# A change to a kernel

A Trainium2 kernel in Tile. Each change is traced through the code before it is run; then its result is given, and at the end why.

## The inputs

From the reference program:

~~~python
D_MODEL = 1024
BATCH = 1
SEQ = 256
DEPTH = 2
EPS = 1e-6
HEAD_DIM = 64
ATTN_Q_HEADS = 8
ATTN_KV_HEADS = 2
ATTN_GROUP = ATTN_Q_HEADS // ATTN_KV_HEADS
ATTN_WIDTH = ATTN_Q_HEADS * HEAD_DIM
KV_WIDTH = ATTN_KV_HEADS * HEAD_DIM
WINDOW = 128
ATTN_BLOCK = WINDOW
ROPE_THETA = 10000.0
SSM_HEADS = 8
SSM_HEAD_DIM = 64
SSM_WIDTH = SSM_HEADS * SSM_HEAD_DIM
SSM_GROUPS = 2
SSM_HEADS_PER_GROUP = SSM_HEADS // SSM_GROUPS
SSM_STATE = 128
CONV_WIDTH = 4
CONV_CH = SSM_WIDTH + 2 * SSM_GROUPS * SSM_STATE
CHUNK = 128
MIX_WIDTH = ATTN_WIDTH + SSM_WIDTH
IN_WIDTH = ATTN_WIDTH + 2 * KV_WIDTH + SSM_WIDTH + CONV_CH + SSM_HEADS
IN_SPLITS = [ATTN_WIDTH,
             ATTN_WIDTH + KV_WIDTH,
             ATTN_WIDTH + 2 * KV_WIDTH,
             ATTN_WIDTH + 2 * KV_WIDTH + SSM_WIDTH,
             ATTN_WIDTH + 2 * KV_WIDTH + SSM_WIDTH + CONV_CH]
FFN_DIM = 2816
N_EXPERTS = 8
TOP_K = 2
EXPERT_DIM = 3584
MOE_BLOCK = 256
N_DENSE = (DEPTH + 1) // 2
~~~

The reference program's inputs, by name, type and shape:

~~~text
x: float32 [1, 256, 1024]
c: float32 [1, 1024]
positions: int32 [1, 256]
ada_w: float32 [2, 1024, 6144]
ada_b: float32 [2, 6144]
norm_mix_g: float32 [2, 1024]
norm_ffn_g: float32 [2, 1024]
w_in: float32 [2, 1024, 2312]
w_out: float32 [2, 1024, 1024]
attn_sinks: float32 [2, 8]
conv_w: float32 [2, 4, 1024]
conv_b: float32 [2, 1024]
dt_bias: float32 [2, 8]
a_log: float32 [2, 8]
d_skip: float32 [2, 8]
ssm_norm_g: float32 [2, 512]
ffn_w_gate: float32 [1, 1024, 2816]
ffn_w_up: float32 [1, 1024, 2816]
ffn_w_down: float32 [1, 2816, 1024]
router_w: float32 [1, 1024, 8]
moe_w_gate: float32 [1, 8, 1024, 3584]
moe_w_up: float32 [1, 8, 1024, 3584]
moe_w_down: float32 [1, 8, 3584, 1024]
final_norm_g: float32 [1024]
~~~

## The kernel

This version passes the check below. Parts that the changes do not touch are left out, as marked.

~~~python
import numpy as np
from contextlib import ExitStack
import concourse.bass as bass
import concourse.tile as tile
from concourse import mybir
F32 = mybir.dt.float32
F32R = mybir.dt.float32r
I32 = mybir.dt.int32
U32 = mybir.dt.uint32
AF = mybir.ActivationFunctionType
OP = mybir.AluOpType
AX = mybir.AxisListType
P = 128
D = 1024
KT = D // P
T = 256
# ... lines 17 to 19 left out
FFN = 2816
# ... lines 21 to 24 left out
RAW = 2080
# ... lines 26 to 40 left out
class Weight:
# ... lines 42 to 47 left out
    def hi(self, k, a=0, b=None):
        return self._at(0, k)[:, a:b]
    def lo(self, k, a=0, b=None):
        return self._at(1, k)[:, a:b]
class Stream:
# ... lines 53 to 57 left out
        self.tiles = {}
# ... lines 59 to 70 left out
            t = self.raw_pool.tile([P, RAW], F32, name="raw")
# ... lines 72 to 79 left out
    def _split(self):
# ... lines 81 to 92 left out
        hi = self.split_pool.tile([P, RAW // 2], F32R, name="hi")
        lo = self.split_pool.tile([P, RAW // 2], F32R, name="lo")
        nc.scalar.activation(hi[:, :h], t[:, a:a + h], AF.Copy)
        nc.vector.tensor_tensor(lo[:, :h], t[:, a:a + h], hi[:, :h].bitcast(F32), op=OP.subtract)
        self.parts[j].append((hi, lo))
# ... lines 98 to 103 left out
    def prime(self, n=LOOK):
        while self.split_count < self.used_count + n and self._split():
            pass
    def take(self, tag, nk):
        j = self.next
        u = self.units[j]
        assert u["kind"] == "w" and u["tag"] == tag, (u["tag"], tag)
        self.next += 1
        while j not in self.parts or len(self.parts[j]) < 2:
            assert self._split()
        return Weight(self.parts.pop(j), nk, u["n"] // nk)
    def used(self):
        self.used_count += 1
        self.prime()
    def take_raw(self, tag):
        j = self.next
        u = self.units[j]
        assert u["kind"] == "raw" and u["tag"] == tag, (u["tag"], tag)
# ... lines 122 to 126 left out
def trunk(ctx, tc, x, c, positions, ada_w, ada_b, norm_mix_g, norm_ffn_g, w_in, w_out, attn_sinks,
# ... lines 128 to 130 left out
    V, A, G, PE = nc.vector, nc.scalar, nc.gpsimd, nc.tensor
    const = ctx.enter_context(tc.tile_pool(name="const", bufs=1))
    raw_pool = ctx.enter_context(tc.tile_pool(name="raws", bufs=RAW_BUFS))
    split_pool = ctx.enter_context(tc.tile_pool(name="splits", bufs=SPLIT_BUFS))
    act = ctx.enter_context(tc.tile_pool(name="act", bufs=1))
    psum = ctx.enter_context(tc.tile_pool(name="psum", bufs=1, space=bass.MemoryType.PSUM))
    def ps(tag):
        return psum.tile([P, 512], F32, name="ps_" + tag, tag=tag, bufs={"w": 3, "m": 3, "d": 1, "a": 1}[tag])
    def bcast_rows(src, n, off=0):
        return bass.AP(tensor=src.tensor, offset=src.offset + off, ap=[[0, P], [1, n]])
    units = []
    def add_w(tag, loads, n):
        units.append(dict(kind="w", tag=tag, loads=loads, n=n))
    def add_cols(tag, w2d, c0, width):
        for kh in range(2):
            src = w2d[kh * 512:(kh + 1) * 512, c0:c0 + width].rearrange("(k p) f -> p k f", p=P)
            add_w(tag, [(0, 4 * width, src)], 4 * width)
    def add_rows(tag, w2d, r0, nrow):
        src = w2d[r0:r0 + nrow * P, :].rearrange("(k p) f -> p k f", p=P)
        add_w(tag, [(0, nrow * D, src)], nrow * D)
# ... lines 151 to 157 stand in the diff
            if width == 256:
                src = w_in[l, :, c0:c0 + width].rearrange("(k p) f -> p k f", p=P)
                out_.append(lambda s=src, t=tag: add_w((t, l), [(0, 8 * 256, s)], 8 * 256))
            else:
                for kh in range(2):
                    src = w_in[l, kh * 512:(kh + 1) * 512, c0:c0 + width].rearrange("(k p) f -> p k f", p=P)
                    out_.append(lambda s=src, t=tag, w=width: add_w((t, l), [(0, 4 * w, s)], 4 * w))
        return out_
    FCH = [(i * 512, min(512, FFN - i * 512)) for i in range((FFN + 511) // 512)]
    def ffn_units():
        out_ = []
        for ci, (c0, w) in enumerate(FCH):
            for half in range(0, w, 256):
                for wt, tag in ((ffn_w_gate[0], "g"), (ffn_w_up[0], "u")):
                    src = wt[:, c0 + half:c0 + half + 256].rearrange("(k p) f -> p k f", p=P)
                    out_.append(lambda s=src, t=tag: add_w((t, "ffn"), [(0, 2048, s)], 2048))
                src = ffn_w_down[0, c0 + half:c0 + half + 256, :].rearrange("(k p) f -> p k f", p=P)
                out_.append(lambda s=src: add_w(("d", "ffn"), [(0, 2048, s)], 2048))
        return out_
# ... lines 177 to 187 stand in the diff
        f()
    for k in range(KT):
        add_ada(0, 1, k)
    for k2 in range(4):
        add_ada_half(0, 0, k2)
    wo_units(0)
# ... lines 194 to 199 left out
    for i, f in enumerate(ffn_units()):
# ... lines 201 to 207 left out
    def add_down(e, ch):
        for hf in range(2):
            add_rows(("d", e), moe_w_down[0, e], ch * 512 + hf * 256, 2)
    pend_d = None
    for e in range(NE):
        for ch in range(7):
# ... lines 214 to 219 left out
    S = Stream(nc, raw_pool, split_pool, units)
    xtok = act.tile([P, 2, D], F32, name="xtok", tag="A8")
    for b in range(2):
        nc.sync.dma_start(xtok[:, b, :], x[0, b * P:(b + 1) * P, :])
    rows1 = act.tile([P, P], F32, name="rows1", tag="sq", bufs=3)
    rows2 = act.tile([P, P], F32, name="rows2", tag="sq", bufs=3)
    o = 0
    col = {}
    for nm, t, n in (("nmg", norm_mix_g, 16), ("nfg", norm_ffn_g, 16), ("ng", ssm_norm_g, 8),
                     ("cb", conv_b, 16), ("cw", conv_w, 64), ("fg", final_norm_g, 8)):
        src = bass.AP(tensor=t.tensor, offset=t.offset, ap=[[P, n], [1, P]])
        nc.scalar.dma_start(rows1[o:o + n, :], src)
        col[nm] = o
# ... lines 233 to 235 left out
    S.pump()
    small = const.tile([P, 4, DEPTH * 8], F32)
    for i, t in enumerate((attn_sinks, dt_bias, a_log, d_skip)):
# ... lines 239 to 250 left out
    ident = const.tile([P, P], F32)
    V.tensor_scalar(ident, jp, 0.0, None, op0=OP.is_equal)
    tri = const.tile([P, P], F32)
    V.tensor_scalar(tri, jp, 0.0, None, op0=OP.is_ge)
    before = const.tile([P, P], F32)
    V.tensor_scalar(before, jp, 0.0, None, op0=OP.is_gt)
# ... lines 257 to 274 left out
    vt = const.tile([P, P], F32)
# ... lines 276 to 286 left out
    xT = const.tile([P, KT, T], F32)
# ... lines 288 to 322 left out
    V.tensor_tensor(rwl, rw, rwh.bitcast(F32), op=OP.subtract)
# ... lines 324 to 337 left out
    def ada_late(l, g, k):
        j, t = S.take_raw(("ada", l, g, k))
        if k == 0:
            ada_acc[g] = act.tile([P, 2048], F32, name="adacc", tag=("A8", "B8", "xbc")[g])
# ... lines 342 to 344 left out
        S.release(j)
# ... lines 346 to 350 left out
    def ada_out(l, g, p):
        r = act.tile([P, 512], F32, name="adar", tag="adar")
        A.activation(r, p, AF.Copy)
        p2 = ps("a")
        for i in range(4):
            PE.transpose(p2[:, i * P:(i + 1) * P], r[:, i * P:(i + 1) * P], ident)
# ... lines 357 to 359 left out
    def ada_half(l, part, k2):
        j, t = S.take_raw(("adah", l, part, k2))
# ... lines 362 to 364 left out
        for k in range(2):
            kk = k2 * 2 + k
            for i in range(2):
                q = k * 2 + i
                PE.matmul(p[32 * q:32 * q + 32, :], ct[:, kk:kk + 1].to_broadcast([P, 32]),
                          t[:, k * D + i * 512:k * D + (i + 1) * 512], start=(k2 == 0), stop=(k2 == 3))
        S.release(j)
        if k2 == 3:
            r = act.tile([P, 512], F32, name="adar", tag="adar")
            A.activation(r, p, AF.Copy)
            p2 = ps("a")
            for i in range(4):
                PE.transpose(p2[:, i * P:(i + 1) * P], r[:, i * P:(i + 1) * P], ident)
# ... lines 378 to 382 left out
    def mod(l, i):
        return modT[l][:, i * 8:(i + 1) * 8]
    def rsqrt(ss, scale, n, tag):
        v = act.tile([P, 2 * n], F32, name="rs_v", tag="rs_v")
        vh = v[:, n:2 * n]
        ti = act.tile([P, n], I32, name="rs_i", tag="rs_i")
        y = act.tile([P, n], I32, name="rs_y" + tag, tag="rs_y" + tag)
        t = act.tile([P, n], F32, name="rs_t", tag="rs_t")
        V.tensor_scalar(v[:, 0:n], ss, scale, EPS, op0=OP.mult, op1=OP.add)
        V.tensor_scalar(vh, ss, -0.5 * scale, -0.5 * EPS, op0=OP.mult, op1=OP.add)
        V.tensor_scalar(ti, v[:, 0:n].bitcast(I32), 1, None, op0=OP.logical_shift_right)
# ... lines 394 to 405 stand in the diff
            self.p = None
        def add(self, k):
            if self.p is None:
                self.p = ps("m")
            sq = act.tile([P, T], F32, name="sq", tag="sq", bufs=3)
            A.activation(sq, xT[:, k, :], AF.Square)
            i = k % 4
            PE.matmul(self.p[32 * i:32 * i + 32, 0:T], ones[:, 0:32], sq, start=(k < 4), stop=(k >= 4))
        def rstd(self):
            part = act.tile([P, T], F32, name="npart", tag="kT")
            A.activation(part, self.p[:, 0:T], AF.Copy)
# ... lines 417 to 419 left out
            return rsqrt(p2[:, 0:2], 1.0 / D, 2, "n")
        def rstd_bc(self):
            y = self.rstd()
            p3 = ps("m")
            for b in range(2):
                PE.matmul(p3[:, b * P:(b + 1) * P], y[:, b:b + 1].to_broadcast([P, P]), ident, start=True, stop=True)
            return p3[:, 0:T]
    def make_amp(l, which):
        amp = act.tile([P, KT], F32, name="amp", tag="amp", bufs=2)
        g = vt[:, col["nmg" if which == 0 else "nfg"] + l * 8:][:, 0:8]
        V.scalar_tensor_tensor(amp, mod(l, 3 * which + 1), 1.0, g, op0=OP.add, op1=OP.mult)
        return amp
    def modulate(norm, l, which, amp, full=None):
        r = norm.rstd_bc()
        hi = act.tile([P, KT, T], F32R, name="act_hi", tag="act_hi")
        lo = act.tile([P, KT, T], F32R, name="act_lo", tag="act_lo")
        sh = mod(l, 3 * which)
        for k in range(KT):
            t = act.tile([P, T], F32, name="nt", tag="sq", bufs=3)
            V.scalar_tensor_tensor(t, xT[:, k, :], amp[:, k:k + 1], r, op0=OP.mult, op1=OP.mult)
            A.activation(hi[:, k, :], t, AF.Identity, bias=sh[:, k:k + 1])
            if full is not None:
                V.tensor_scalar(full[:, k, :], t, sh[:, k:k + 1], None, op0=OP.add)
            V.scalar_tensor_tensor(lo[:, k, :], t, sh[:, k:k + 1], hi[:, k, :].bitcast(F32), op0=OP.add, op1=OP.subtract)
        return hi, lo
    def mm3(o_, s_hi, s_lo, m_hi, m_lo, start, stop):
        PE.matmul(o_, s_hi, m_hi, start=start, stop=False, skip_group_check=True)
        PE.matmul(o_, s_hi, m_lo, start=False, stop=False, skip_group_check=True)
        PE.matmul(o_, s_lo, m_hi, start=False, stop=stop, skip_group_check=True)
    chains = []
    def spawn(gen):
        chains.append([gen, 0])
    def tick(n=1):
        for _ in range(n):
            for ch in list(chains):
                if ch[1] > 0:
                    ch[1] -= 1
                    continue
                try:
                    w_ = next(ch[0])
                    ch[1] = (w_ or 1) - 1
                except StopIteration:
                    chains.remove(ch)
    def drain():
        while chains:
            tick()
    def feat_tile(l, h, tag, width, extra):
        hi, lo = h
        b0, b1 = ps("w"), ps("w")
        bx = ps("m") if extra else None
        for kh in range(2):
            w = S.take((tag, l), 4)
            for hf in range(2):
                if extra:
                    for k in (2 * hf, 2 * hf + 1):
                        kk_ = kh * 4 + k
                        mm3(bx[0:8, 0:T], w.hi(k, 512, 520), w.lo(k, 512, 520), hi[:, kk_, :], lo[:, kk_, :],
                            kk_ == 0, kk_ == KT - 1)
                for i in range(4):
                    b = (b0, b1)[i // 2][:, (i % 2) * T:(i % 2 + 1) * T]
                    for k in (2 * hf, 2 * hf + 1):
                        kk_ = kh * 4 + k
                        mm3(b, w.hi(k, i * P, (i + 1) * P), w.lo(k, i * P, (i + 1) * P), hi[:, kk_, :], lo[:, kk_, :],
                            kk_ == 0 and i % 2 == 0, kk_ == KT - 1)
                    if i == 1:
                        tick()
                S.used()
                tick()
        return b0, b1, bx
    def tok_tile(l, h, tag, width):
        hi, lo = h
        bs = [ps("w"), ps("w")]
        nk = 2048 // width
        for kh in range(KT // nk):
            w = S.take((tag, l), nk)
            for hf in range(2):
                for b in range(2):
                    for k in range(hf * nk // 2, (hf + 1) * nk // 2):
                        kk_ = kh * nk + k
                        mm3(bs[b][:, 0:width], hi[:, kk_, b * P:(b + 1) * P], lo[:, kk_, b * P:(b + 1) * P],
                            w.hi(k), w.lo(k), kk_ == 0, kk_ == KT - 1)
                    if b == 0:
                        tick()
                S.used()
                tick()
        return bs
    def hv(t):
        return t.rearrange("p (h d) -> p h d", h=8)
    def per_head(t):
        return t[:, :, None].to_broadcast([P, 8, 64])
    def mixer(l, h):
        xbc = act.tile([P, 8, T], F32, name="xbc", tag="xbc")
        zy = act.tile([P, 2, 2, 512], F32, name="zy", tag="B8")
# ... lines 513 to 522 stand in the diff
        acs = act.tile([P, 16], F32, name="acs", tag="acs")
        nacs = act.tile([P, 16], F32, name="nacs", tag="nacs")
        eac = act.tile([P, 16], F32, name="eac", tag="eac")
        dtr = act.tile([8, T], F32, name="dtr", tag="kT")
# ... lines 527 to 533 stand in the diff
            n = nh * 64
            m1 = act.tile([P, 512], F32, name="rm1", tag="rm", bufs=2)
            m2 = act.tile([P, 512], F32, name="rm2", tag="rm", bufs=2)
            sv = src.rearrange("p (h d) -> p h d", d=64)
            m1v = m1[:, 0:n].rearrange("p (h d) -> p h d", d=64)
            m2v = m2[:, 0:n].rearrange("p (h d) -> p h d", d=64)
            V.tensor_tensor(m1v, sv, cs2[:, 0, b, :][:, None, :].to_broadcast([P, nh, 64]), op=OP.mult)
            for a_, b_ in ((0, 32), (32, 0)):
                sn = cs2[:, 1, b, a_:a_ + 32][:, None, :].to_broadcast([P, nh, 32])
                V.tensor_tensor(m2v[:, :, a_:a_ + 32], sv[:, :, b_:b_ + 32], sn, op=OP.mult)
            if nh == 8:
                dv_, a_, b_ = (t.rearrange(f, g=2, d=64) for t, f in ((dst, "p (i g d) -> p g i d"),
                                                                     (m1[:, 0:n], "p (g i d) -> p g i d"),
                                                                     (m2[:, 0:n], "p (g i d) -> p g i d")))
# ... lines 548 to 560 stand in the diff
            yield 1
            late["kT"] = act.tile([P, T], F32, name="kT", tag="kT")
            A.activation(late["kT"], p[:, 0:T], AF.Copy)
            ready.add("k")
        def attn_unit(n, g, hf):
            kT = late["kT"]
            nk = T if n else P
            nh = 2 if n else 4
            sm = act.tile([P, 512], F32, name="sm", tag="sm", bufs=4)
            smv = sm.rearrange("p (a b) -> p a b", a=nh)
            bk = ps("m")
            bkv = bk.rearrange("p (a b) -> p a b", a=nh)
            PE.matmul(bk, identb, (amask2 if n else amask4).rearrange("p a b -> p (a b)"), start=True, stop=False,
                      skip_group_check=True)
            for j in range(nh):
                i = hf * 2 + j if n else j
# ... lines 577 to 579 left out
            st = act.tile([P, 4, 4], F32, name="st", tag="st", bufs=3)
            mx, es, rs, rd = (st[:, i_, 0:nh] for i_ in range(4))
            h0 = l * 8 + g * 4 + (hf * 2 if n else 0)
            skv = sink_bc[:, h0:h0 + nh]
            V.tensor_reduce(mx, bkv, axis=AX.X, op=OP.max)
            V.scalar_tensor_tensor(mx, mx, 0.125, skv, op0=OP.mult, op1=OP.max)
            V.tensor_tensor(es, skv, mx, op=OP.subtract)
            V.tensor_scalar(mx, mx, -1.0, None, op0=OP.mult)
            yield 1
            A.activation(es, es, AF.Exp)
            for j in range(nh):
                A.activation(smv[:, j, :], bkv[:, j, :], AF.Exp, bias=mx[:, j:j + 1], scale=0.125, accum_out=rs[:, j:j + 1])
            yield 1
            V.tensor_tensor(rs, rs, es, op=OP.add)
# ... lines 594 to 599 stand in the diff
                for j in range(nh):
                    o_ = (kb * nh + j) * P
                    PE.transpose(p_[:, o_:o_ + P], smv[:, j, kb * P:(kb + 1) * P], ident)
            yield 1
            pt = act.tile([P, nb, nh, P], F32, name="pt", tag="pt", bufs=2)
            A.activation(pt.rearrange("p a b t -> p (a b t)"), p_, AF.Copy)
            yield 1
            av = ps("m")
            for j in range(nh):
                o_ = av[64 * (j % 2):64 * (j % 2) + 64, (j // 2) * P:(j // 2 + 1) * P]
                for kb in range(nb):
                    PE.matmul(o_, vtok[:, kb, g * 64:(g + 1) * 64], pt[:, kb, j, :], start=(kb == 0), stop=(kb == nb - 1))
            yield 1
            m0 = g * 2 + (hf if n else 0)
            A.activation(mix[:, m0:m0 + nh // 2, n * P:(n + 1) * P],
# ... lines 615 to 640 stand in the diff
                ci = base + i
                cw = [vt[:, col["cw"] + (l * 4 + j) * 8 + ci:][:, 0:1] for j in range(4)]
                cb = vt[:, col["cb"] + l * 8 + ci:][:, 0:1]
                acc = xbc[:, ci, :]
                A.activation(acc, src, AF.Identity, scale=cw[3], bias=cb)
                for s_ in (1, 2, 3):
                    V.scalar_tensor_tensor(acc[:, s_:], src[:, :T - s_], cw[3 - s_], acc[:, s_:], op0=OP.mult, op1=OP.add)
                yield 1
            A.activation(xbc[:, base:base + 4, :], xbc[:, base:base + 4, :], AF.Silu)
        mts = {}
        mixed = []
        ready = set()
        def wait_for(*keys):
            while not all(k in ready for k in keys):
                yield 1
        def bc_chain(b0, b1, bx):
            v_, e_, u_, s_, q_, _ = (dv[:, i, :] for i in range(6))
            A.activation(dtr, bx[0:8, 0:T], AF.Copy)
            yield 1
            dt_ps = ps("m")
            for b in range(2):
                PE.transpose(dt_ps[:, b * 8:(b + 1) * 8], dtr[:, b * P:(b + 1) * P], ident[0:8, 0:8])
# ... lines 663 to 667 left out
            yield from conv(b0, b1, 4)
# ... lines 669 to 684 left out
            ready.add("dt")
# ... lines 686 to 693 left out
            A.activation(cbm.rearrange("p i t -> p (i t)"), cb_ps, AF.Copy)
# ... lines 695 to 700 left out
            for g in range(2):
                PE.transpose(bt_ps[:, g * P:(g + 1) * P], xbc[:, 4 + g, 0:P], ident)
            yield 1
            A.activation(btok.rearrange("p g n -> p (g n)"), bt_ps[:, 0:2 * P], AF.Copy)
            A.activation(eac[:, 8:16], acs[:, 8:16], AF.Exp)
            yield 1
            for ch in range(2):
                for g in range(2):
                    spawn(decay(ch, g))
                    yield 3
        def decay(ch, g):
            bc = ps("m")
            PE.matmul(bc, identb, dmask4.rearrange("p a b -> p (a b)"), start=True, stop=False, skip_group_check=True)
            for h4 in range(4):
                hh = ch * 8 + g * 4 + h4
                PE.matmul(bc[:, h4 * P:(h4 + 1) * P], dta[:, hh:hh + 1].to_broadcast([P, P]), tri, start=False, stop=True,
                          skip_group_check=True)
            yield 1
            mt = act.tile([P, 4, P], F32, name="mt", tag="mt" if ch == 0 else "sm", bufs=2 if ch == 0 else 4)
            mts[ch, g] = mt
            for h4 in range(4):
                hh = ch * 8 + g * 4 + h4
                A.activation(mt[:, h4, :], bc[:, h4 * P:(h4 + 1) * P], AF.Exp, bias=nacs[:, hh:hh + 1])
            if ch == 0:
                ec = eac[:, g * 4:g * 4 + 4]
                V.tensor_tensor(ec, bc.rearrange("p (h t) -> p h t", h=4)[:, :, P - 1], acs[:, g * 4:g * 4 + 4], op=OP.subtract)
                A.activation(ec, ec, AF.Exp)
            yield 1
            G.tensor_tensor(mt, mt, cbm[:, ch * 2 + g, :][:, None, :].to_broadcast([P, 4, P]), op=OP.mult)
            ready.add(("decay", ch, g))
        def x_chain(b0, b1):
# ... lines 732 to 738 stand in the diff
                    PE.transpose(p[:, i * P:(i + 1) * P], xbc[:, i, b * P:(b + 1) * P], ident)
                yield 1
                V.tensor_tensor(hv(xd[:, b, :]), hv(p), per_head(dt[:, b * 8:(b + 1) * 8]), op=OP.mult)
                V.tensor_tensor(hv(xs[:, b, :]), hv(p), per_head(dsk_bc[:, hcols]), op=OP.mult)
                if b == 0:
                    yield from wait_for(("decay", 0, 0), ("decay", 0, 1))
                    G.tensor_tensor(hv(xdd), hv(xd[:, 0, :]), per_head(eac[:, 0:8]), op=OP.mult)
            ready.add("xt")
            yield from wait_for(("decay", 0, 0), ("decay", 0, 1))
            yield 1
            st_ps = ps("m")
            for g in range(2):
                PE.matmul(st_ps[:, g * 256:(g + 1) * 256], btok[:, g, :], xdd[:, g * 256:(g + 1) * 256], start=True, stop=True)
            yield 1
            A.activation(hp, st_ps, AF.Copy)
            for ch in range(2):
                y = yv[:, ch, :]
                yield from wait_for(("decay", ch, 0), ("decay", ch, 1))
# ... lines 757 to 762 left out
                    for g in range(2):
                        PE.matmul(yoff[:, g * 256:(g + 1) * 256], xbc[:, 6 + g, P:T], hp[:, g * 256:(g + 1) * 256],
                                  start=True, stop=True)
                yield 1
                V.tensor_tensor(y, yd, xs[:, ch, :], op=OP.add)
                if ch == 1:
# ... lines 769 to 849 stand in the diff
        dn = [ps("w"), ps("w"), ps("w"), ps("d")]
        nh = FFN // 256
        count = [0]
        def filler():
            count[0] += 1
            for _ in range(ada_at[count[0] - 1]):
                fill.pop(0)()
        def proj(tag, i):
            b = ps("m")
            w = S.take((tag, "ffn"), 8)
            for hf in range(2):
                for m_ in range(2):
                    for k in range(4 * hf, 4 * hf + 4):
                        mm3(b[:, m_ * T:(m_ + 1) * T], w.hi(k, m_ * P, (m_ + 1) * P), w.lo(k, m_ * P, (m_ + 1) * P),
                            hi[:, k, :], lo[:, k, :], k == 0 and m_ == 0, k == KT - 1)
                S.used()
            filler()
            return b
        def down(i, hh, hl):
            w = S.take(("d", "ffn"), 2)
            for k in range(2):
                for m_ in range(8):
                    mm3(dn[m_ // 2][:, (m_ % 2) * T:(m_ % 2 + 1) * T], w.hi(k, m_ * P, (m_ + 1) * P),
                        w.lo(k, m_ * P, (m_ + 1) * P), hh[:, k, :], hl[:, k, :],
                        i == 0 and k == 0 and m_ % 2 == 0, i == nh - 1 and k == 1)
                S.used()
            filler()
        for i in range(nh):
            g = proj("g", i)
            u = proj("u", i)
            sg = act.tile([P, 512], F32, name="sg", tag="rm", bufs=2)
            A.activation(sg, g, AF.Silu)
            V.tensor_tensor(sg, sg, u, op=OP.mult)
            hh = act.tile([P, 2, T], F32R, name="hh", tag="mt", bufs=2)
            hl = act.tile([P, 2, T], F32R, name="hl", tag="pt", bufs=2)
            sgv = sg.rearrange("p (a b) -> p a b", a=2)
            A.activation(hh, sgv, AF.Copy)
            V.tensor_tensor(hl, sgv, hh.bitcast(F32), op=OP.subtract)
            down(i, hh, hl)
        assert not fill
# ... lines 890 to 897 left out
    def overflow_expert(e, ecol, slot, gfull, htok_h, htok_l):
# ... lines 899 to 904 left out
        for b in range(2):
            V.scalar_tensor_tensor(junk, slot[:, b, :], 1.0, sel, op0=OP.mult, op1=OP.mult, accum_out=so[:, b:b + 1])
            V.tensor_copy(mvo[:, b, 0:1], tok1[:, b:b + 1])
            V.scalar_tensor_tensor(junk, gfull[:, b, :], 1.0, sel, op0=OP.mult, op1=OP.mult, accum_out=mvo[:, b, 1:2])
            V.tensor_scalar(so[:, b:b + 1], so[:, b:b + 1], -float(CAP), None, op0=OP.add)
            V.tensor_scalar(oh[:, b, :], iota_t[:, 0:P], so[:, b:b + 1], None, op0=OP.is_equal)
        V.tensor_scalar(ecol, ecol, 1.0, None, op0=OP.add)
        p_ = ps("m")
        for b in range(2):
            PE.matmul(p_[:, 0:2], oh[:, b, :], mvo[:, b, :], start=(b == 0), stop=(b == 1))
        info = act.tile([P, 2], F32, name="oinfo", tag="oinfo")
        V.tensor_copy(info, p_[:, 0:2])
        xg = act.tile([P, KT, P], F32, name="oxg", tag="act_hi")
        for k in range(KT):
            p_ = ps("m")
            n = 0
            for src in (htok_h, htok_l):
                for b in range(2):
                    PE.matmul(p_[:, 0:P], src[:, b, k * P:(k + 1) * P].bitcast(F32), oh[:, b, :], start=(n == 0), stop=(n == 3))
                    n += 1
            V.tensor_copy(xg[:, k, :], p_[:, 0:P])
        def load(w, r0, c0):
            t = act.tile([P, 512], F32, name="ow", tag="rm", bufs=2)
            nc.sync.dma_start(t, w[0, bass.ds(e, 1), r0:r0 + P, c0:c0 + 512].rearrange("e p f -> p (e f)"))
            return t
        y = (ps("d"), ps("a"))
        for ch in range(7):
            gu = []
            for w in (moe_w_gate, moe_w_up):
# ... lines 934 to 936 left out
                gu.append(b)
            sg = act.tile([P, 512], F32, name="osg", tag="mt", bufs=2)
            A.activation(sg, gu[0], AF.Silu)
            V.tensor_tensor(sg, sg, gu[1], op=OP.mult)
            p_ = ps("m")
            for j in range(4):
                PE.transpose(p_[:, j * P:(j + 1) * P], sg[:, j * P:(j + 1) * P], ident)
            ht = act.tile([P, 512], F32, name="oht_", tag="pt", bufs=2)
            V.tensor_copy(ht, p_)
            for j in range(4):
# ... lines 947 to 961 stand in the diff
        lg = ps("m")
        n = 0
        for k in range(KT):
            for a_, b_ in ((rwh, hi), (rwh, lo), (rwl, hi), (rwl, lo)):
                PE.matmul(lg[0:8, 0:T], a_[:, k, :], b_[:, k, :], start=(n == 0), stop=(n == 4 * KT - 1))
# ... lines 967 to 970 left out
        for b in range(2):
            PE.transpose(lt[:, b * 8:(b + 1) * 8], lgs[:, b * P:(b + 1) * P], ident[0:8, 0:8])
# ... lines 973 to 976 left out
        slot = act.tile([P, 2, NE], F32, name="slot", tag="slot")
        for b in range(2):
            mx = act.tile([P, 8], F32, name="mx8", tag="mx8", bufs=2)
            ix = act.tile([P, 8], U32, name="ix8", tag="ix8", bufs=2)
            fx = act.tile([P, 2], F32, name="fx", tag="fx", bufs=2)
            gg = act.tile([P, 4], F32, name="gg", tag="gg", bufs=2)
            oh = act.tile([P, 2, NE], F32, name="oh8", tag="oh8", bufs=2)
# ... lines 984 to 986 left out
            V.tensor_tensor(gg[:, 0:1], mx[:, 1:2], mx[:, 0:1], op=OP.subtract)
# ... lines 988 to 1008 left out
        htok_h = act.tile([P, 2, D], F32R, name="htok_h", tag="A8")
        htok_l = act.tile([P, 2, D], F32R, name="htok_l", tag="B8")
        for b in range(2):
            for hf in range(2):
                p_ = ps("w")
                for k in range(4):
                    PE.transpose(p_[:, k * P:(k + 1) * P], hfull[:, hf * 4 + k, b * P:(b + 1) * P], ident)
# ... lines 1016 to 1023 left out
        def onehot(e):
# ... lines 1025 to 1028 left out
            p_ = ps("m")
# ... lines 1030 to 1037 left out
        def gather(oh):
            n_ = 0
            for src, dst in ((htok_h, xgh), (htok_l, xgl)):
                for k2 in range(4):
                    p_ = ps("m")
# ... lines 1043 to 1057 left out
        def proj(tag, e, b):
            q = e % 2
            for kh in range(2):
                w = S.take((tag, e), 4)
                for k in range(4):
                    kk_ = kh * 4 + k
# ... lines 1064 to 1067 left out
        def transp(sg):
            p_ = ps("m")
# ... lines 1070 to 1086 left out
        def combine(e, y):
            gcol = inf[:, e, 1:2]
            yh, yl = [], []
            for n_ in range(2):
                yh.append(act.tile([P, 512], F32R, name="yh", tag="sm", bufs=4))
                yl.append(act.tile([P, 512], F32R, name="yl", tag="sm", bufs=4))
                A.activation(yh[n_], y[n_], AF.Copy, scale=gcol)
                V.scalar_tensor_tensor(yl[n_], y[n_], gcol, yh[n_].bitcast(F32), op0=OP.mult, op1=OP.subtract)
            oht = act.tile([P, T], F32R, name="oht", tag="kr")
# ... lines 1096 to 1098 left out
            def piece(m2):
                p_ = ps("m")
                for k in range(2):
                    m_ = m2 * 2 + k
                    c0 = m_ % 4 * P
                    PE.matmul(p_[:, k * T:(k + 1) * T], yh[m_ // 4][:, c0:c0 + P], oht, start=True, stop=False)
                    PE.matmul(p_[:, k * T:(k + 1) * T], yl[m_ // 4][:, c0:c0 + P], oht, start=False, stop=True)
                for k in range(2):
                    m_ = m2 * 2 + k
# ... lines 1108 to 1115 left out
        for e in range(NE):
            for ch in range(7):
# ... lines 1118 to 1126 left out
                A.activation(sg, g, AF.Silu)
# ... lines 1128 to 1138 left out
        while pend:
# ... lines 1140 to 1143 left out
    norm = Norm()
    for k in range(KT):
        norm.add(k)
# ... lines 1147 to 1149 left out
    h = modulate(norm, 0, 0, amp)
    m = mixer(0, h)
    for k in range(KT):
        ada_step(0, 1, k)
        tick()
    for k2 in range(4):
        ada_half(0, 0, k2)
        tick()
    norm = Norm()
    out_proj(0, m, norm)
    amp = make_amp(0, 1)
    h = modulate(norm, 0, 1, amp)
# ... lines 1162 to 1164 left out
    norm = Norm()
    for m_ in range(8):
        V.scalar_tensor_tensor(xT[:, m_, :], dn[m_ // 2][:, (m_ % 2) * T:(m_ % 2 + 1) * T], mod(0, 5)[:, m_:m_ + 1],
                               xT[:, m_, :], op0=OP.mult, op1=OP.add)
        norm.add(m_)
    amp = make_amp(1, 0)
    h = modulate(norm, 1, 0, amp)
    m = mixer(1, h)
    norm = Norm()
    out_proj(1, m, norm)
    amp = make_amp(1, 1)
    hfull = act.tile([P, KT, T], F32, name="hfull", tag="xbc")
    h = modulate(norm, 1, 1, amp, full=hfull)
    last = moe(h, hfull)
    norm = Norm()
    for m2, f in enumerate(last):
# ... lines 1181 to 1187 stand in the diff
    for b in range(2):
        for hf in range(2):
            p_ = ps("w")
            for k in range(4):
                PE.transpose(p_[:, k * P:(k + 1) * P], xT[:, hf * 4 + k, b * P:(b + 1) * P], ident)
            sl = slice(hf * 512, (hf + 1) * 512)
            V.scalar_tensor_tensor(ot[:, b, sl], p_, rt[:, b:b + 1], fgb[:, sl], op0=OP.mult, op1=OP.mult)
            nc.sync.dma_start(out[0, b * P:(b + 1) * P, sl], ot[:, b, sl])
_INS = ["x", "c", "positions", "ada_w", "ada_b", "norm_mix_g", "norm_ffn_g", "w_in", "w_out", "attn_sinks", "conv_w",
# ... lines 1197 to 1200 left out
def kernel(**inputs):
    import concourse.bacc as bacc
    from concourse.bass_utils import run_bass_kernel_spmd
    nc = bacc.Bacc("TRN2", target_bir_lowering=False, num_devices=1)
    arrays, args = {}, []
    for name in _INS:
        a = np.ascontiguousarray(inputs[name])
        arrays["in_" + name] = a
        args.append(nc.dram_tensor("in_" + name, a.shape, mybir.dt.from_np(a.dtype), kind="ExternalInput").ap())
    f = inv_freq_table()
    arrays["in_inv_freq"] = f
    args.append(nc.dram_tensor("in_inv_freq", f.shape, mybir.dt.from_np(f.dtype), kind="ExternalInput").ap())
    args.append(nc.dram_tensor("out_0", (1, T, D), F32, kind="ExternalOutput").ap())
# ... lines 1214 to 1217 left out
~~~

## The check

Each version is built for the chip and then run in the instruction-level simulator with its race detector on. The run must end, and the outputs must be finite and agree with the reference within bounds. A version can fail by a data race, a semaphore race, a deadlock, NaN or inf, wrong values, a read of memory that it has not written, or a refusal by the build. The simulator fills memory that was never written with NaN and refuses most reads of bytes that still belong to an earlier tile. Tile gives a tile its slot at its first write; tiles of one tag take their slots in the order in which the code first writes them, while other ready work may be reordered; a deadlock over slots is found when the kernel is built. The race detector takes semaphore waits and drains, with what follows from them, as order. Queue order serves between TensorE's matmuls and transposes, except in the row-tile case below; on another engine it does not order a compute instruction's write after an earlier compute instruction's read, whatever the distance. It also counts as data races, when nothing orders them, two engines on one PSUM bank and 32-partition quadrant, reads included; two matmuls from different row tiles of one tiling mode into one bank and quadrant; and two Pool instructions in which different Q7 cores both read or both write the same 16 partitions, the cores being counted from each operand's start partition. A wait on an engine's compute instruction covers its earlier compute instructions. Most reads of SBUF or PSUM bytes last written under another tensor's name are refused, padding included.

## Change 1, to the kernel above

~~~diff
--- before.py
+++ after.py
@@ -151,7 +151,7 @@
     def add_ada(l, g, k):
         units.append(dict(kind="raw", tag=("ada", l, g, k), n=2048,
                           loads=[(0, 2048, ada_w[l, k * P:(k + 1) * P, g * 2048:(g + 1) * 2048])]))
-    WIN = [("bc", 1792, 520), ("x", 1280, 512), ("kvz", 512, 512), ("z1", 1024, 256), ("q", 0, 512)]
+    WIN = [("bc", 1792, 520), ("x", 1280, 512), ("q", 0, 512), ("kv", 512, 256), ("z0", 768, 256), ("z1", 1024, 256)]
     def win_units(l):
         out_ = []
         for tag, c0, width in WIN:
@@ -177,11 +177,10 @@
     def add_ada_half(l, part, k2):
         src = ada_w[l, k2 * 2 * P:(k2 + 1) * 2 * P, 4096 + part * D:4096 + (part + 1) * D].rearrange("(k p) f -> p k f", p=P)
         units.append(dict(kind="raw", tag=("adah", l, part, k2), n=2048, loads=[(0, 2048, src)]))
+    WO_ORDER = (2, 3, 0, 1)
     def wo_units(l):
-        for kh in (1, 0):
-            for c0 in (0, 512):
-                src = w_out[l, kh * 512:(kh + 1) * 512, c0:c0 + 512].rearrange("(k p) f -> p k f", p=P)
-                add_w(("wo", l), [(0, 2048, src)], 2048)
+        for kp in WO_ORDER:
+            add_rows(("wo", l), w_out[l], kp * 256, 2)
     for k in range(KT):
         add_ada(0, 0, k)
     for f in win_units(0):
@@ -394,12 +393,9 @@
         V.tensor_scalar(y, ti, -1.0, float(0x5F3759DF), op0=OP.mult, op1=OP.add)
         yf = y.bitcast(F32)
         for _ in range(3):
-            for c_ in range(n):
-                yc = yf[:, c_:c_ + 1]
-                V.scalar_tensor_tensor(t[:, c_:c_ + 1], yc, vh[:, c_:c_ + 1], yc, op0=OP.mult, op1=OP.mult)
-            for c_ in range(n):
-                yc = yf[:, c_:c_ + 1]
-                V.scalar_tensor_tensor(yc, t[:, c_:c_ + 1], 1.5, yc, op0=OP.add, op1=OP.mult)
+            V.tensor_tensor(t, yf, yf, op=OP.mult)
+            V.tensor_tensor(t, t, vh, op=OP.mult)
+            V.scalar_tensor_tensor(yf, t, 1.5, yf, op0=OP.add, op1=OP.mult)
         return yf
     class Norm:
         def __init__(self):
@@ -513,10 +509,10 @@
         zs, yv = zy[:, 0], zy[:, 1]
         xx = act.tile([P, 2, 2, 512], F32, name="xx", tag="A8")
         xs, xd = xx[:, 0], xx[:, 1]
+        mix = xs.rearrange("p b (a t) -> p (b a) t", t=T)
         vtok = act.tile([P, 2, P], F32, name="vtok", tag="vtok")
         kr = act.tile([P, 2, P], F32, name="kr", tag="kr")
         qT = xbc[:, 0:4, :]
-        mix = act.tile([P, 4, T], F32, name="mix", tag="mix")
         hcols = slice(l * 8, (l + 1) * 8)
         dv = act.tile([P, 6, 16], F32, name="dv", tag="dv")
         dta = act.tile([P, 16], F32, name="dta", tag="dta")
@@ -527,7 +523,7 @@
         late = {}
         cbm = act.tile([P, 4, P], F32, name="cbm", tag="cbm")
         btok = act.tile([P, 2, P], F32, name="btok", tag="btok")
-        gs = act.tile([P, 4], F32, name="gs", tag="gs")
+        gs = act.tile([P, 2, 2], F32, name="gs", tag="gs")
         hp = act.tile([P, 512], F32, name="hp", tag="hp")
         dt = dv[:, 5, :]
         def rope(src, nh, b, dst):
@@ -548,13 +544,12 @@
                 V.tensor_tensor(dv_, a_, b_, op=OP.add)
             else:
                 V.tensor_tensor(dst, m1[:, 0:n], m2[:, 0:n], op=OP.add)
-        units_a = ((1, 0, 0), (1, 1, 0), (1, 0, 1), (1, 1, 1), (0, 0, 0), (0, 1, 0))
+        units_a = ((1, 0, 0), (1, 0, 1), (0, 0, 0), (1, 1, 0), (1, 1, 1), (0, 1, 0))
         def k_chain(bs):
             for b in range(2):
                 rope(bs[b][:, 0:P], 2, b, kr[:, b, :])
                 A.activation(vtok[:, b, :], bs[b][:, P:2 * P], AF.Copy)
-                A.activation(zs[:, b, 0:256], bs[b][:, 256:512], AF.Silu)
-            yield 3
+            yield 1
             p = ps("m")
             for b in range(2):
                 PE.transpose(p[:, b * P:(b + 1) * P], kr[:, b, :], ident)
@@ -594,6 +589,7 @@
             V.reciprocal(rd, rs)
             V.tensor_tensor(smv, smv, rd[:, :, None].to_broadcast([P, nh, nk]), op=OP.mult)
             yield 1
+            yield from wait_for("y")
             p_ = ps("m")
             nb = 2 if n else 1
             for kb in range(nb):
@@ -615,26 +611,31 @@
                          av[:, 0:nh // 2 * P].rearrange("p (i t) -> p i t", t=P), AF.Copy)
             ready.add(("attn", n, g, hf))
         def q_chain(bsq):
+            qrs = {}
+            for b in (1, 0):
+                qrs[b] = act.tile([P, 512], F32, name="qr", tag="qr", bufs=2)
+                rope(bsq[b], 8, b, qrs[b])
+                yield 1
             yield from wait_for("xt")
             for b in (1, 0):
-                qr = act.tile([P, 512], F32, name="qr", tag="qr")
-                rope(bsq[b], 8, b, qr)
-                yield 2
                 p = ps("m")
                 for i in range(4):
-                    PE.transpose(p[:, i * P:(i + 1) * P], qr[:, i * P:(i + 1) * P], ident)
+                    PE.transpose(p[:, i * P:(i + 1) * P], qrs[b][:, i * P:(i + 1) * P], ident)
                 yield 1
                 A.activation(qT[:, :, b * P:(b + 1) * P], p.rearrange("p (i t) -> p i t", i=4), AF.Copy)
-                if b == 1:
-                    yield from wait_for("k")
-                    spawn(attn_unit(1, 0, 0))
-                    yield 2
-                    spawn(attn_unit(1, 1, 0))
-                    yield 1
-            yield 1
-            for u in units_a[2:]:
+            yield from wait_for("k")
+            for i, u in enumerate(units_a):
+                if i == 2:
+                    yield from wait_for("y")
                 spawn(attn_unit(*u))
                 yield 2
+        def mix_chain(g):
+            yield from wait_for("win", *(("attn",) + u for u in units_a if u[1] == g))
+            mhi, mlo = mixed
+            i = 2 * g
+            A.activation(mhi[:, i:i + 2, :], mix[:, i:i + 2, :], AF.Copy)
+            V.tensor_tensor(mlo[:, i:i + 2, :], mix[:, i:i + 2, :], mhi[:, i:i + 2, :].bitcast(F32), op=OP.subtract)
+            ready.add(("mix", g))
         def conv(b0, b1, base):
             for i in range(4):
                 src = (b0, b1)[i // 2][:, (i % 2) * T:(i % 2 + 1) * T]
@@ -732,7 +733,7 @@
             yield from conv(b0, b1, 0)
             yield 1
             yield from wait_for("dt")
-            xdd = act.tile([P, 512], F32, name="xdd", tag="rm", bufs=2)
+            xdd = act.tile([P, 512], F32, name="xdd", tag="xdd")
             for b in range(2):
                 p = ps("m")
                 for i in range(4):
@@ -769,81 +770,76 @@
                     t_ = act.tile([P, 512], F32, name="yo", tag="rm", bufs=2)
                     V.tensor_tensor(hv(t_), hv(yoff), per_head(eac[:, 8:16]), op=OP.mult)
                     V.tensor_tensor(y, y, t_, op=OP.add)
-                yield from wait_for("z")
-                V.tensor_tensor(y, y, zs[:, ch, :], op=OP.mult)
-                yield 1
-                for g in range(2):
-                    j_ = act.tile([P, 256], F32, name="gj", tag="gj")
-                    A.activation(j_, y[:, g * 256:(g + 1) * 256], AF.Square, accum_out=gs[:, ch * 2 + g:ch * 2 + g + 1])
-                yield 1
-                r = rsqrt(gs[:, ch * 2:ch * 2 + 2], 1.0 / 256, 2, "g")
-                yield 1
-                for g in range(2):
-                    V.tensor_scalar(y[:, g * 256:(g + 1) * 256], y[:, g * 256:(g + 1) * 256], r[:, g:g + 1], None, op0=OP.mult)
-                yield 1
-                p_ = ps("m")
-                for i in range(4):
-                    PE.transpose(p_[:, i * P:(i + 1) * P], y[:, i * P:(i + 1) * P], ident)
-                yield from wait_for("q")
-                yield 1
-                mhi, mlo = mixed
-                for i in range(4):
-                    gcol = vt[:, col["ng"] + l * 4 + i:][:, 0:1]
-                    dh = mhi[:, 4 + i, ch * P:(ch + 1) * P]
-                    A.activation(dh, p_[:, i * P:(i + 1) * P], AF.Copy, scale=gcol)
-                    V.scalar_tensor_tensor(mlo[:, 4 + i, ch * P:(ch + 1) * P], p_[:, i * P:(i + 1) * P], gcol, dh.bitcast(F32),
-                                           op0=OP.mult, op1=OP.subtract)
-            ready.add("ssm")
+            ready.add("y")
+        def ssm_out(g):
+            yield from wait_for("y", ("z", g))
+            yg = yv[:, :, g * 256:(g + 1) * 256]
+            V.tensor_tensor(yg, yg, zs[:, :, g * 256:(g + 1) * 256], op=OP.mult)
+            yield 1
+            for ch in range(2):
+                j_ = act.tile([P, 256], F32, name="gj", tag="gj")
+                A.activation(j_, yg[:, ch, :], AF.Square, accum_out=gs[:, g, ch:ch + 1])
+            yield 1
+            r = rsqrt(gs[:, g, :], 1.0 / 256, 2, "g")
+            yield 1
+            for ch in range(2):
+                V.tensor_scalar(yg[:, ch, :], yg[:, ch, :], r[:, ch:ch + 1], None, op0=OP.mult)
+            yield 1
+            p_ = ps("m")
+            for i in range(2):
+                for ch in range(2):
+                    o_ = i * T + ch * P
+                    PE.transpose(p_[:, o_:o_ + P], yg[:, ch, i * P:(i + 1) * P], ident)
+            yield from wait_for("win")
+            yield 1
+            mhi, mlo = mixed
+            for i in range(2):
+                m_ = 4 + g * 2 + i
+                gcol = vt[:, col["ng"] + l * 4 + g * 2 + i:][:, 0:1]
+                A.activation(mhi[:, m_, :], p_[:, i * T:(i + 1) * T], AF.Copy, scale=gcol)
+                V.scalar_tensor_tensor(mlo[:, m_, :], p_[:, i * T:(i + 1) * T], gcol, mhi[:, m_, :].bitcast(F32),
+                                       op0=OP.mult, op1=OP.subtract)
+            ready.add(("ssm", g))
         S.prime()
         spawn(bc_chain(*feat_tile(l, h, "bc", 520, True)))
         spawn(x_chain(*feat_tile(l, h, "x", 512, False)[:2]))
-        spawn(k_chain(tok_tile(l, h, "kvz", 512)))
-        bz = tok_tile(l, h, "z1", 256)
-        for b in range(2):
-            A.activation(zs[:, b, 256:512], bz[b][:, 0:256], AF.Silu)
-        ready.add("z")
-        bsq = tok_tile(l, h, "q", 512)
+        spawn(q_chain(tok_tile(l, h, "q", 512)))
+        spawn(k_chain(tok_tile(l, h, "kv", 256)))
+        for g in range(2):
+            spawn(ssm_out(g))
+            spawn(mix_chain(g))
+        for g in range(2):
+            bz = tok_tile(l, h, f"z{g}", 256)
+            for b in range(2):
+                A.activation(zs[:, b, g * 256:(g + 1) * 256], bz[b][:, 0:256], AF.Silu)
+            ready.add(("z", g))
         mhi = act.tile([P, KT, T], F32R, name="mx_hi", tag="act_hi")
         mlo = act.tile([P, KT, T], F32R, name="mx_lo", tag="act_lo")
-        ready.add("q")
-        spawn(q_chain(bsq))
         mixed.extend((mhi, mlo))
-        def mix_chain():
-            yield from wait_for(*((("attn",) + u) for u in units_a))
-            for i in range(0, 4, 2):
-                A.activation(mhi[:, i:i + 2, :], mix[:, i:i + 2, :], AF.Copy)
-                V.tensor_tensor(mlo[:, i:i + 2, :], mix[:, i:i + 2, :], mhi[:, i:i + 2, :].bitcast(F32), op=OP.subtract)
-            ready.add("mix")
-        spawn(mix_chain())
+        ready.add("win")
         return mhi, mlo, ready
     def out_proj(l, m, norm):
         mhi, mlo, ready = m
-        while "ssm" not in ready:
-            tick()
         banks = [ps("w"), ps("w"), ps("w"), ps("d")]
-        for kh in (1, 0):
-            for c2 in range(2):
-                w = S.take(("wo", l), 4)
-                for hf in range(2):
-                    for i in range(4):
-                        m_ = c2 * 4 + i
-                        b = banks[m_ // 2][:, (m_ % 2) * T:(m_ % 2 + 1) * T]
-                        for k in (2 * hf, 2 * hf + 1):
-                            kk_ = kh * 4 + k
-                            mm3(b, w.hi(k, i * P, (i + 1) * P), w.lo(k, i * P, (i + 1) * P), mhi[:, kk_, :], mlo[:, kk_, :],
-                                kk_ == 4 and i % 2 == 0, kk_ == 3)
-                        if kh == 0 and hf == 1:
-                            V.scalar_tensor_tensor(xT[:, m_, :], b, mod(l, 2)[:, m_:m_ + 1], xT[:, m_, :],
-                                                   op0=OP.mult, op1=OP.add)
-                            norm.add(m_)
-                        if kh == 1 and i == 1:
-                            tick()
-                    S.used()
-                    if kh == 1:
+        for n, kp in enumerate(WO_ORDER):
+            while (("mix", kp) if kp < 2 else ("ssm", kp - 2)) not in ready:
+                tick()
+            w = S.take(("wo", l), 2)
+            for k in range(2):
+                kk_ = 2 * kp + k
+                last = n == 3 and k == 1
+                for m_ in range(8):
+                    b = banks[m_ // 2][:, (m_ % 2) * T:(m_ % 2 + 1) * T]
+                    mm3(b, w.hi(k, m_ * P, (m_ + 1) * P), w.lo(k, m_ * P, (m_ + 1) * P), mhi[:, kk_, :], mlo[:, kk_, :],
+                        n == 0 and k == 0 and m_ % 2 == 0, last)
+                    if last:
+                        V.scalar_tensor_tensor(xT[:, m_, :], b, mod(l, 2)[:, m_:m_ + 1], xT[:, m_, :], op0=OP.mult, op1=OP.add)
+                        norm.add(m_)
+                    if m_ == 3:
                         tick()
-            if kh == 1:
-                drain()
-                assert "mix" in ready
+                S.used()
+                tick()
+        assert not chains
     def ffn(h, fill):
         hi, lo = h
         fill = list(fill)
@@ -947,15 +943,16 @@
                 for n in range(2):
                     PE.matmul(y[n], ht[:, j * P:(j + 1) * P], load(moe_w_down, ch * 512 + j * P, n * 512),
                               start=(ch == 0 and j == 0), stop=(ch == 6 and j == 3))
-        ys = act.tile([P, D], F32, name="oys", tag="mix")
+        ys = []
         for n in range(2):
-            V.tensor_scalar(ys[:, n * 512:(n + 1) * 512], y[n], info[:, 1:2], None, op0=OP.mult)
+            ys.append(act.tile([P, 512], F32, name="oys", tag="qr", bufs=2))
+            V.tensor_scalar(ys[n], y[n], info[:, 1:2], None, op0=OP.mult)
         oht = act.tile([P, T], F32, name="ooht", tag="kT")
         V.tensor_scalar(info[:, 0:1], info[:, 0:1], -1.0, None, op0=OP.add)
         V.tensor_scalar(oht, iota_t, info[:, 0:1], None, op0=OP.is_equal)
         for m_ in range(KT):
             p_ = ps("m")
-            PE.matmul(p_[:, 0:T], ys[:, m_ * P:(m_ + 1) * P], oht, start=True, stop=True)
+            PE.matmul(p_[:, 0:T], ys[m_ // 4][:, m_ % 4 * P:(m_ % 4 + 1) * P], oht, start=True, stop=True)
             V.scalar_tensor_tensor(xT[:, m_, :], p_[:, 0:T], mod(1, 5)[:, m_:m_ + 1], xT[:, m_, :], op0=OP.mult, op1=OP.add)
     def moe(h, hfull):
         hi, lo = h
@@ -1181,7 +1178,7 @@
         f()
         norm.add(2 * m2)
         norm.add(2 * m2 + 1)
-    fgb = act.tile([P, D], F32, name="fgb", tag="mix")
+    fgb = act.tile([P, D], F32, name="fgb", tag="B8")
     nc.scalar.dma_start(fgb, bcast_rows(final_norm_g, D))
     rt = norm.rstd()
     ot = act.tile([P, 2, D], F32, name="ot", tag="A8")
~~~

### Trace

1. Hunks in order.
 - WIN: the unit list changes from bc, x, kvz, z1, q to bc, x, q, kv, z0, z1.
 - `wo_units`: four row blocks through `add_rows`, in the order 2, 3, 0, 1.
 - `rsqrt`: column loops become [P,n] operations.
 - `mix`: its tag disappears, and it becomes a view of `xs` in `xx` (tag A8).
 - `gs`: shape [P,2,2]. `units_a`: reordered. `k_chain`: loses z.
 - `attn_unit`: waits for "y" before `p_`.
 - `q_chain`: two `qr` tiles, rope before "xt", spawns gated on "k" and "y".
 - `mix_chain(g)` and `ssm_out(g)`: one chain per group. `xdd`: its own tag.
 - `out_proj`: loop over `WO_ORDER`, ending in `assert not chains`.
 - `oys`: tag qr, two tiles. `fgb`: tag B8.

2. WIN columns. The splits give q 0:512, k 512:640, v 640:768, z 768:1280, xBC 1280:2304, dt 2304:2312. kv at 512 with width 256 covers k and v, which `k_chain` reads as 0:P and P:2P. z0 starts at 768 and z1 at 1024; they land at `g * 256` of `zs`. Unit count: before 2+2+2+1+2 = 9, now 2+2+2+1+1+1 = 9, so interleaving by count in unprinted lines sees the same number. Takes run bc, x, q, kv, z0, z1 with tags `f"z{g}"`; the assertion in `take` holds.

3. `wo` units. `add_rows(("wo", l), w_out[l], kp * 256, 2)` gives n = 2*1024 = 2048. `S.take(("wo", l), 2)` yields nk = 2 and width 1024, the form `down` uses with `take(("d","ffn"), 2)`. `S.used()` runs once per k, twice per take, for two split parts. Row block kp covers kk_ = 2kp and 2kp+1: kp=2 reads features 512..767, which are mhi[4:6], group 0 of the SSM. This agrees.

4. `rsqrt`. t = y*y, then t*vh with vh = -0.5*(scale*ss+EPS), then (t+1.5)*y. This is the old formula, since the old step was (y*vh)*y. `v` is [P,2n], so `vh` is [P,n]; all operands are SBUF fp32 starting at partition 0. The in-place write to `yf` is same-address elementwise. `gs[:, g, :]` is [P,2], matching n = 2.

5. `mix` over `xs`. `xs` is [P,2,512] with strides 512 and 1, so "(b a) t" merges to [P,4,256] with stride 256. Can an attention unit overwrite `xs` before `V.tensor_tensor(y, yd, xs[:, ch, :], op=OP.add)`? The write comes after `yield from wait_for("y")` in every unit, and `ready.add("y")` follows the ch loop. The write is therefore traced after the reads, on the same tile, so dependency tracking orders it. Closed by that wait.

6. `mix` coverage. Group g owns (1,g,0), (1,g,1), (0,g,0). The n=1 units write m0 = 2g+hf, columns 128:256; the n=0 unit writes 2g:2g+2, columns 0:128. All of mix[2g:2g+2] is written before `mix_chain(g)` reads it, whose filter is `u[1] == g`.

7. `qT` over `xbc[:, 0:4]`: the transposes of x are traced before `ready.add("xt")`, and q evacuation waits for "xt". `yoff` reads `xbc[:, 6 + g]`, disjoint from it.

8. Slots of tag sm (4). `decay(1, g)` takes two. Units 0 and 1 take one each and hold them through the "y" wait. Does a third unit arrive before "y"? `if i == 2: yield from wait_for("y")` stops it. 2+2 = 4, so x_chain, which needs both ch=1 decays, gets its slots in either order.

9. Slots of tag rm (2). Rope takes m1 and m2; `yo` takes one. A held `xdd` would span the decay wait, but it now has its own tag. The two `qr` tiles wait for "xt" and have two slots. Nothing on the way to "xt" needs qr or holds rm.

10. PSUM w (3). While kv is emitted: q holds two, kv b=0 takes the third, a tick emits rope of `bsq[1]`, which frees one for kv b=1. Rope needs only rm, so the slots return. z0 and z1 are freed by Silu into `zs`. `out_proj` then takes three w and d.

11. PSUM m (3). `ssm_out(0)` may hold its `p_` until "win", whose evacuation needs the act_hi slot, hence the last z1 matmul. The steady attention pattern adds a bk, a p_ and an av, so a fourth bank can be wanted in code order. Is that a cycle? bk is released by Exp, p_ by the copy to `pt`, and av by the copy to `mix`; none of these waits for the blocked tile. Two pt slots suffice: units 0 and 1 fill two and then read them in `av`, and unit 2 reaches its `p_` later. The z1 matmuls write w, not m, so they remain ready. No cycle is visible.

12. Single buffer `rs_yg`. If "y" comes after z1, both `ssm_out` chains run in step: group 1's `y` is written in code before group 0's scale reads `r`. Its first write waits for group 0's `V.tensor_scalar(yg[:, ch, :], ...)`, which depends on group 0's `r` and squares only. That ready work can go ahead of the blocked write, as the statement on slots allows. This is the most exposed slot, yet it forms no cycle.

13. `ssm_out` layout. `p_` columns are i*T + ch*P; output tile 4+2g+i over T tokens takes `p_[:, i*T:(i+1)*T]`. gcol index l*4+g*2+i is right. Sum of squares per (token block ch, group g) is over 256. The activation and the vector operation read one PSUM bank; as the Trainium skill's PSUM page warns, two engine reads collide there, but both touch the same tile, which is serialized.

14. `out_proj` accumulation. start holds for n=0, k=0, even m_. That matmul clears the whole bank; the odd half, issued next, finds clear bits and overwrites, which is the PSUM page's rule for groups sharing a bank. Later n accumulate. At n=3, k=1, the vector read of one half and the matmul into the other half are ordered as one bank of one tensor. `norm.add` takes m only here.

15. `assert not chains`. The wait for ("mix", 1) comes after ssm 0, ssm 1 and mix 0. Each `ready.add` of these is the generator's last line, so it ends in that call. `q_chain` ends two ticks after its last spawn, sooner than that unit's seven stages; x, k, bc and decay end before "y" or the units. The list is empty.

16. act_hi for `mx_hi`: evacuations wait for "win", set after all projections of `h` were traced. No reader sees an unwritten part, since each kp waits for its own key.

17. Space: mix frees 4096 bytes; xdd adds 2048 and a second qr adds 2048. Net zero. `oys` halves index `ys[m_ // 4]` correctly. `fgb` is 4 KiB in the 8 KiB slot of B8, after `htok_l`'s last use.

18. Forecast: no fault was followed to a failure. The riskiest new access is `mix` over `xs`, closed by `yield from wait_for("y")`; the remaining doubt is slot order in m and `rs_yg`. A pass is expected.

Verdict before the run: it passes the check (chance of passing: 82 in 100).

### Result

The version passed the check.

## Why change 1 passed

A near version deadlocked:

~~~text
DeadlockException: Deadlock detected!
Tile rm2_934 (needed by I-936, InstTensorTensor from kernel.py::538) is waiting for a slot of tag 'rm' of pool 'act' (bufs=2); all of that tag's slots are held by rm1_933, xdd_779.
Tile hi_1527 (needed by I-1529, InstActivation from kernel.py::95) is waiting for a slot of tag 'hi' (without tag= or offset=, a tile's tag is its name) of pool 'splits' (bufs=5); all of that tag's slots are held by hi_1448, hi_1452, hi_1487, hi_1491, hi_1497.
Tile adacc_1953 (needed by I-1954, InstTensorScalarPtr from kernel.py::341) is waiting for a slot of tag 'A8' of pool 'act' (bufs=1); all of that tag's slots are held by xx_361.
[cut]
~~~

From that version to this one (the hunks that bear on the fault; 7 others are left out):

~~~diff
--- before.py
+++ after.py
@@ -727,5 +734,5 @@
             yield 1
             yield from wait_for("dt")
-            xdd = act.tile([P, 512], F32, name="xdd", tag="rm", bufs=2)
+            xdd = act.tile([P, 512], F32, name="xdd", tag="xdd")
             for b in range(2):
                 p = ps("m")
~~~

The place most easily broken is tag `rm`, which has two slots. `rope` needs both at once for `m1` and `m2`, and `q_chain` may now run it, as `k_chain` already could, while `x_chain` is under way and before "xt". This version gives `xdd` its own slot with `tag="xdd"`, so it can no longer hold half of the pair.

The near version kept `tag="rm", bufs=2` for `xdd`. Its message names the result: `rm2_934` waits while `rm1_933` and `xdd_779` hold both slots. `xdd` is released only by the `st_ps` matmuls. The printed part does not say what held those back. Likely a later chain's `p = ps("m")`, such as the one in `k_chain` that reads `kr`, stood ahead of `st_ps` in the order of tag `m` and itself needed the blocked `rope`. The `hi_1527` and `adacc_1953` entries are likely work stuck behind this.

The 7 other hunks between the two versions are not printed here; no printed part of the message ties them to it. The deciding rule, slots given at first write and in code order within a tag, is stated with the check.

In the kernel before the change, `xdd` also sat in `rm`, but `q_chain` ran its rope only after `yield from wait_for("xt")`.

On a chip. No chip run of this version is shown, and a pass in the simulator leaves that open.

The trace in hindsight. Step 9 decided it: it names `rope`'s two `rm` tiles and closes on `xdd` having its own tag.

Its reason is false where it says "A held `xdd` would span the decay wait". The first write of `xdd`, the `G.tensor_tensor`, comes after that wait, and the repeated wait is already met. What it spans is the time until the `st_ps` matmuls read it. The step did not join that to the `m` order.

The result settles the doubts of steps 11 and 12 about `m` and `rs_yg`: the build found no cycle. Step 2 leans on left-out interleaving lines. Recounts of steps 2, 15 and 17 hold: 9 units each way, seven stages by the printed yields, 4096 bytes against 2048 + 2048.

To carry over. When a change moves a helper that needs every slot of a tag ahead of a wait, check which other tile of that tag can be live there, and whether its last reader can be queued, through another tag's order, behind that helper's result.
